# A change to a kernel

A Trainium2 kernel in Tile. Each change is traced through the code before it is run; then its result is given, and at the end why.

## The inputs

From the reference program:

~~~python
D_MODEL = 1024
BATCH = 1
SEQ = 256
DEPTH = 2
CHUNK = 64
RET_HEADS = 4
RET_QK_DIM = 256
RET_V_DIM = 512
RET_QK_W = RET_HEADS * RET_QK_DIM
RET_V_W = RET_HEADS * RET_V_DIM
ROPE_THETA = 10000.0
CONV_CH = D_MODEL
CONV_WIDTH = 31
MEM_LEN = 256
X_HEADS = 4
X_HEAD_DIM = D_MODEL // X_HEADS
FFN_DIM = 2816
FFN_CONV_WIDTH = 3
IN_SPLITS = (RET_QK_W, RET_QK_W, RET_V_W, RET_V_W, 2 * CONV_CH, 2 * D_MODEL)
IN_W = sum(IN_SPLITS)
RMS_EPS = 1e-6
LN_EPS = 1e-5
kernel_name = "hybrid_retention_conformer_stream_block"
_drawn_inputs = setup_inputs
def setup_inputs(seed: int = 0) -> dict:
    key = jax.random.key(seed)
    ks = iter(jax.random.split(key, 32))
    f32 = jnp.float32
    L, D = DEPTH, D_MODEL
    def w(shape, fan_in):
        return jax.random.normal(next(ks), shape, f32) * (fan_in ** -0.5)
    def gain(shape):
        return 1.0 + 0.02 * jax.random.normal(next(ks), shape, f32)
    def bias(shape):
        return 0.02 * jax.random.normal(next(ks), shape, f32)
    x = jax.random.normal(next(ks), (BATCH, SEQ, D), f32)
    mem = jax.random.normal(next(ks), (BATCH, MEM_LEN, D), f32)
    positions = jnp.broadcast_to(jnp.arange(SEQ, dtype=jnp.int32)[None, :], (BATCH, SEQ))
    return {
        "x": x,
        "mem": mem,
        "positions": positions,
        "norm_mix_g": gain((L, D)),
        "w_in": w((L, D, IN_W), D),
        "b_gate": bias((L, 2 * D)),
        "ret_gn_g": gain((L, RET_V_W)),
        "w_ret_out": w((L, RET_V_W, D), RET_V_W),
        "conv_dw_w": w((L, CONV_WIDTH, CONV_CH), CONV_WIDTH),
        "conv_dw_b": bias((L, CONV_CH)),
        "conv_ln_g": gain((L, CONV_CH)),
        "conv_ln_b": bias((L, CONV_CH)),
        "w_conv_out": w((L, CONV_CH, D), CONV_CH),
        "b_conv_out": bias((L, D)),
        "w_mix_out": w((L, D, D), D),
        "norm_xattn_g": gain((L, D)),
        "norm_mem_g": gain((L, D)),
        "w_xq": w((L, D, D), D),
        "w_xkv": w((L, D, 2 * D), D),
        "w_xo": w((L, D, D), D),
        "norm_ffn_g": gain((L, D)),
        "w_up": w((L, D, 2 * FFN_DIM), D),
        "ffn_dw_w": w((L, FFN_CONV_WIDTH, FFN_DIM), FFN_CONV_WIDTH),
        "ffn_dw_b": bias((L, FFN_DIM)),
        "w_down": w((L, FFN_DIM, D), FFN_DIM),
        "norm_final_g": gain((D,)),
    }
def setup_inputs(seed=0):
    import zlib
    import numpy as np
    out = dict(_drawn_inputs(seed))
    spreads = {}
    factors = {'b_gate': 8.0,
     'ret_gn_g': 5.891,
     'conv_dw_b': 2.724,
     'conv_ln_g': 4.966,
     'conv_ln_b': 5.858,
     'b_conv_out': 3.632,
     'norm_xattn_g': 8.0,
     'norm_mem_g': 8.0,
     'norm_ffn_g': 2.809,
     'ffn_dw_b': 4.129,
     'norm_final_g': 2.85}
    for name, (base, spread) in spreads.items():
        noise = np.random.default_rng([zlib.crc32(name.encode()), seed]).standard_normal(out[name].shape)
        drawn = base * np.exp(spread * noise) if base else spread * noise
        out[name] = __import__('jax').numpy.asarray(drawn.astype(out[name].dtype))
    for name, factor in factors.items():
        out[name] = (out[name] * factor).astype(out[name].dtype)
    return out
~~~

## The kernel

This version passes the check below.

~~~python
from contextlib import ExitStack
import concourse.bass as bass
import concourse.tile as tile
from concourse import mybir
from concourse._compat import with_exitstack
F32 = mybir.dt.float32
F32R = mybir.dt.float32r
I32 = mybir.dt.int32
AF = mybir.ActivationFunctionType
ALU = mybir.AluOpType
P = 128
D = 1024
KT = 8
N = 256
DEPTH = 2
HEADS = 4
TAPS = 31
FFN = 2816
FT = 22
CHUNK = 64
RMS_EPS = 1e-6
LN_EPS = 1e-5
MAGIC = 12582912.0
COLS = {}
_at = 0
for _n, _w in (("norm_mix_g", 8), ("b_gate", 16), ("ret_gn_g", 16), ("conv_dw_w", 8 * TAPS),
               ("conv_dw_b", 8), ("conv_ln_g", 8), ("conv_ln_b", 8), ("b_conv_out", 8),
               ("norm_xattn_g", 8), ("norm_mem_g", 8), ("norm_ffn_g", 8),
               ("ffn_dw_w", FT * 3), ("ffn_dw_b", FT)):
    COLS[_n] = (_at, _w)
    _at += _w
LAYER_COLS = _at
N_COLS = DEPTH * LAYER_COLS + 8
Q0, K0, V0, G0, C0, S0 = 0, 4, 8, 16, 24, 32
RAWS = 4
UNITS = 4
BLOCKS = 5
BANKS = 7
TEMPS = 8
ROT_BY = 20
CONV_END = 1
MEM_AT = 6
def by_token(x):
    return x.rearrange("p k n -> p (k n)").rearrange("p (t d) -> p t d", t=2)
class Split(tuple):
    def __new__(cls, tile):
        self = super().__new__(cls, (tile[:, :, 0, :], tile[:, :, 1, :]))
        self.tile = tile
        return self
def urgent(fn):
    def wrapped(self, *args, **kwargs):
        with self.tc.high_priority():
            return fn(self, *args, **kwargs)
    return wrapped
class Trunk:
    def __init__(self, ctx, tc, io):
        self.tc, self.nc, self.io = tc, tc.nc, io
        pool = lambda name, bufs, **kw: ctx.enter_context(tc.tile_pool(name=name, bufs=bufs, **kw))
        self.cp = pool("const", 1)
        self.wp = pool("weights", 3)
        self.bp = pool("blocks", 1)
        self.sp = pool("small", 2)
        self.pp = pool("psum", 1, space=bass.MemoryType.PSUM)
        self.steps = []
        self.uid = 0
        self.raws = {}
        self.streaming = False
        self.planned = 0
        self.background = []
    def nm(self, s):
        self.uid += 1
        return f"{s}_{self.uid}"
    def blocks(self, dt=F32):
        return self.bp.tile([P, 2, KT, N], dt, name=self.nm("blk"), tag="blk", bufs=BLOCKS)
    def block(self):
        return self.blocks()[:, 0]
    def halved(self):
        return Split(self.bp.tile([P, KT, 2, N], F32R, name=self.nm("blk"), tag="blk", bufs=BLOCKS))
    def small(self, shape, tag, dt=F32, bufs=2):
        return self.sp.tile([P] + list(shape), dt, name=self.nm(tag), tag=tag, bufs=bufs)
    def temp(self, dt=F32):
        return self.sp.tile([P, 2, N], dt, name=self.nm("t2"), tag="t2", bufs=TEMPS)
    def bank(self, tag="mm", bufs=BANKS):
        return self.pp.tile([P, 2, N], F32, name=self.nm(tag), tag=tag, bufs=bufs)
    def banks(self):
        return [self.bank(), self.bank()]
    def par(self, name, layer, j, w=1):
        at = COLS[name][0] + layer * LAYER_COLS + j
        return self.params[:, at:at + w]
    def step(self, fn, *units):
        self.steps.append((fn, units))
        self.planned += len(units)
    def pair(self, name, layer, c):
        src = self.io[name][layer, c]
        return (src, 0, KT, P), (src, 1024, KT, P)
    def token_pair(self, name, layer, c):
        src = self.io[name][layer, c]
        return (src, 0, 2, 512), (src, 1024, 2, 512)
    def fetch(self, src, parts=1):
        key = (src.tensor.name, src.offset)
        if key not in self.raws:
            raw = self.wp.tile([P, 2048], F32, name=self.nm("raw"), tag="raw", bufs=RAWS)
            n = src.shape[1] // parts
            for i in range(parts):
                self.nc.sync.dma_start(raw[:, i * n:i * n + n], src[:, i * n:i * n + n])
            self.raws[key] = raw
        return self.raws[key]
    def prepare(self, src, at, kt, cols):
        nc, n = self.nc, kt * cols
        raw = self.fetch(src)[:, at:at + n]
        hi = self.wp.tile([P, 1024], F32R, name=self.nm("whi"), tag="whi", bufs=UNITS)
        lo = self.wp.tile([P, 1024], F32R, name=self.nm("wlo"), tag="wlo", bufs=UNITS)
        nc.scalar.activation(hi[:, :n], raw, AF.Copy)
        nc.vector.tensor_tensor(lo[:, :n], raw, hi[:, :n].bitcast(F32), op=ALU.subtract)
        v = lambda t: t[:, :n].rearrange("p (k c) -> p k c", k=kt)
        return v(hi), v(lo)
    def run(self):
        units = [(i, u) for i, s in enumerate(self.steps) for u in s[1]]
        ready, nxt, done = {}, 0, 0
        for i, (fn, mine) in enumerate(self.steps):
            while self.streaming and nxt < len(units) and nxt < done + UNITS:
                c, u = units[nxt]
                ready.setdefault(c, []).append(self.prepare(*u))
                nxt += 1
            fn(*ready.pop(i, []))
            done += len(mine)
            for work in self.background if mine else ():
                items = work["items"]
                left = max(work["by"] - done, 0) // len(mine) + 1
                work["due"] = work["due"] + len(items) / left if items else 0.0
                while items and (work["due"] >= 1.0 or left == 1):
                    items.pop(0)()
                    work["due"] -= 1.0
    def spread_out(self, by):
        work = {"items": [], "by": by, "due": 0.0}
        self.background.append(work)
        return work
    def split(self, src, hi, lo):
        self.nc.scalar.activation(hi, src, AF.Copy)
        self.nc.vector.tensor_tensor(lo, src, hi.bitcast(F32), op=ALU.subtract)
    def feat(self, out, w, u, k0=0, first=True, last=True):
        (wh, wl), (uh, ul) = w, u
        kt = wh.shape[1]
        for k in range(kt):
            a, b = first and k == 0, last and k == kt - 1
            self.nc.tensor.matmul(out, wh[:, k, :], uh[:, k0 + k, :], start=a, stop=False)
            self.nc.tensor.matmul(out, wh[:, k, :], ul[:, k0 + k, :], start=False, stop=False)
            self.nc.tensor.matmul(out, wl[:, k, :], uh[:, k0 + k, :], start=False, stop=b)
    def wide(self, ps, w, u, first=True, last=True):
        kt = w[0].shape[1]
        for k in range(kt):
            self.nc.tensor.matmul(ps, w[0][:, k, :], u.tile[:, k], start=first and k == 0, stop=False)
            self.nc.tensor.matmul(ps[:, 0, :], w[1][:, k, :], u[0][:, k, :], start=False, stop=last and k == kt - 1)
    def wides(self, w, u):
        pair = self.banks()
        for f in range(2):
            self.wide(pair[f], w[f], u)
        return pair
    def add_up(self, pair):
        t = self.temp()
        for f, ps in enumerate(pair):
            self.nc.scalar.activation(t[:, f, :], ps[:, 1, :], AF.Copy)
            self.nc.vector.tensor_tensor(t[:, f, :], ps[:, 0, :], t[:, f, :], op=ALU.add)
        return t
    def tok(self, outs, ws, u, half):
        uh, ul = u
        for i, (wh, wl) in enumerate(ws):
            for j in range(2):
                k = 4 * half + 2 * i + j
                for t, out in enumerate(outs):
                    ts = slice(t * P, t * P + P)
                    mm = lambda a, b, p, q: self.nc.tensor.matmul(out, a[:, k, ts], b[:, j, :], start=p, stop=q)
                    mm(uh, wh, k == 0, False)
                    mm(uh, wl, False, False)
                    mm(ul, wh, False, k == KT - 1)
    def flat_banks(self):
        return [x.rearrange("p t n -> p (t n)") for x in self.banks()]
    def halves(self, x):
        t = self.temp()[:, 0, :]
        self.nc.vector.tensor_tensor(t, x[:, 0, :], x[:, 1, :], op=ALU.add)
        return t
    def tok_sum(self, parts):
        ps = self.bank("nrm", 1)
        for i in range(2):
            for j, t in enumerate(parts):
                self.nc.tensor.matmul(ps[:, 0, i:i + 1], t[:, i * P:i * P + P], self.ones[:, 0:1],
                                      start=j == 0, stop=j == len(parts) - 1)
        return ps
    def spread(self, pending):
        ps, col = pending
        for t in range(2):
            self.nc.tensor.matmul(ps[:, 1, t * P:t * P + P], col[:, t:t + 1].to_broadcast([P, P]), self.ident,
                                  start=True, stop=True)
        return ps[:, 1, :]
    def rsqrt(self, ps, eps):
        m, r = self.small([2], "rs_m"), self.small([2], "rs_r")
        self.nc.vector.tensor_scalar(m, ps[:, 0, 0:2], 1.0 / D, eps, op0=ALU.mult, op1=ALU.add)
        self.nc.gpsimd.tensor_tensor(r, m, self.mhalf, op=ALU.pow)
        return ps, r
    def ssq_add(self, k, n, h):
        nc, q = self.nc, self.temp()
        nc.scalar.activation(q[:, :n, :], h, AF.Square)
        last = self.gain == "final"
        if last and k >= 6:
            self.ssq += [q[:, i, :] for i in range(n)]
            return
        if k and n == 2:
            a = self.temp()
            nc.vector.tensor_tensor(a, self.ssq, q, op=ALU.add)
            q = a
        elif k:
            nc.vector.tensor_tensor(self.ssq[:, k % 2, :], self.ssq[:, k % 2, :], q[:, 0, :], op=ALU.add)
            q = self.ssq
        self.ssq = [self.halves(q)] if k + n == (6 if last else KT) else q
    def rms_scale(self):
        return self.rsqrt(self.tok_sum(self.ssq), RMS_EPS)
    def begin(self, gain=None):
        def fn():
            self.ssq, self.gain = None, gain
            if gain == "final":
                self.out = self.block()
            elif gain:
                self.early = self.halved()
        self.step(fn)
    def gained(self, k, n):
        nc = self.nc
        if self.gain == "final":
            for i in range(k, k + n):
                at = DEPTH * LAYER_COLS + i
                nc.scalar.activation(self.out[:, i, :], self.h[:, i, :], AF.Copy, scale=self.params[:, at:at + 1])
        elif self.gain:
            for i in range(k, k + n):
                hi, lo = (x[:, i, :] for x in self.early)
                g = self.par(*self.gain, i)
                nc.scalar.activation(hi, self.h[:, i, :], AF.Copy, scale=g)
                nc.vector.scalar_tensor_tensor(lo, self.h[:, i, :], g, hi.bitcast(F32), op0=ALU.mult,
                                               op1=ALU.subtract)
    def both(self, ps, w, u, midway=None):
        uh, ul = u
        for k in range(KT):
            if midway and k == KT // 2:
                midway()
            for f in range(2):
                (wh, wl), out = w[f], ps[:, f, :]
                a, b = k == 0 and f == 0, k == KT - 1
                mm = lambda x, y, a, b: self.nc.tensor.matmul(out, x[:, k, :], y[:, k, :], start=a, stop=b,
                                                              skip_group_check=True)
                mm(wh, uh, a, False)
                mm(wh, ul, False, False)
                mm(wl, uh, False, b)
    def each(self, ps, w, u, midway=None):
        for f in range(2):
            self.feat(ps[:, f, :], w[f], u)
            if midway and f == 0:
                midway()
    @urgent
    def scaled(self, ps):
        t = self.temp()
        self.nc.vector.tensor_tensor(t, ps, self.rstd.unsqueeze(1).to_broadcast([P, 2, N]), op=ALU.mult)
        return t
    def ahead(self, chunks, normalise):
        held = []
        def fn(*w, i, evac):
            ps = self.bank()
            held.append((ps, evac))
            midway = {1: self.scale_of_h, 2: normalise}.get(i)
            (self.each if i else self.both)(ps, w, self.early, midway)
            if i >= 2:
                for ps, evac in held:
                    evac(self.scaled(ps))
                held.clear()
        for i, (units, evac) in enumerate(chunks):
            self.step(lambda *w, i=i, evac=evac: fn(*w, i=i, evac=evac), *units)
    @urgent
    def scale_of_h(self):
        self.pending = self.rms_scale()
    @urgent
    def normalise(self, gname, layer):
        r = self.spread(self.pending)
        self.rstd = self.small([N], "rstd", bufs=1)
        self.nc.scalar.activation(self.rstd, r, AF.Copy)
        return self.normed(self.h, r, gname, layer)
    def normed(self, h, rstd, gname, layer):
        nc = self.nc
        s = self.halved()
        for j in range(KT // 2):
            u = self.temp()
            for i in range(2):
                k = 2 * j + i
                nc.vector.scalar_tensor_tensor(u[:, i, :], h[:, k, :], self.par(gname, layer, k),
                                               rstd, op0=ALU.mult, op1=ALU.mult)
            self.split(u, *(x[:, 2 * j:2 * j + 2, :] for x in s))
        return s
    @urgent
    def residual(self, banks, k):
        n = len(banks)
        h = self.h[:, k:k + n, :]
        for f, ps in enumerate(banks):
            for i in range(2):
                self.nc.vector.tensor_tensor(h[:, f, :], ps[:, i, :], h[:, f, :], op=ALU.add)
        self.ssq_add(k, n, h)
        self.gained(k, n)
    def setup(self):
        nc, io = self.nc, self.io
        const = lambda shape, name, dt=F32: self.cp.tile([P] + shape, dt, name=name)
        self.ones = const([P], "ones")
        nc.vector.memset(self.ones, 1.0)
        self.mhalf = const([2], "mhalf")
        nc.vector.memset(self.mhalf, -0.5)
        warm = self.small([1], "warm", bufs=1)
        nc.scalar.activation(warm, self.ones[:, 0:1], AF.Square)
        self.params = const([N_COLS], "params")
        self.h = const([KT, N], "h")
        self.ident = const([P], "ident")
        self.decay = const([HEADS, 384], "decay")
        self.freq, self.pos = const([1], "freq"), const([N], "pos", I32)
        self.cos, self.sin = const([N], "cos"), const([N], "sin")
        first, second, third = (self.pair("w_in", 0, c)[0][0] for c in (C0 + 4, C0, C0 + 5))
        def x(j):
            nc.sync.dma_start(self.h[:, 2 * j:2 * j + 2, :], io["x"][:, 2 * j * N:(2 * j + 2) * N])
        nc.sync.dma_start(self.params[:, :KT], io["params"][:, :KT])
        x(0)
        self.fetch(first, 2)
        x(1)
        x(2)
        x(3)
        self.fetch(second)
        nc.sync.dma_start(self.ident, io["ident"])
        self.fetch(third)
        nc.sync.dma_start(self.params[:, KT:], io["params"][:, KT:])
        nc.sync.dma_start(self.freq, io["freq"])
        nc.sync.dma_start(self.pos, io["pos"].partition_broadcast(P))
        nc.sync.dma_start(self.decay, io["decay"])
        self.begin(("norm_mix_g", 0))
        def split_first():
            for k in range(0, KT, 2):
                self.gained(k, 2)
            self.streaming = True
        def squares():
            for k in range(0, KT, 2):
                self.ssq_add(k, 2, self.h[:, k:k + 2, :])
        self.step(split_first)
        self.step(squares)
    def rotary_tables(self):
        nc, V = self.nc, self.nc.vector
        room = self.block()
        ang, lo, acc, r, f, g, r2, f2 = (room[:, i, :] for i in range(8))
        hi_r = self.small([N], "ang_h", F32R, bufs=1)
        hi = hi_r.bitcast(F32)
        def first():
            V.tensor_copy(f, self.pos)
            V.tensor_scalar(ang, f, self.freq, None, op0=ALU.mult)
            V.tensor_copy(hi_r, ang)
            V.tensor_tensor(lo, ang, hi, op=ALU.subtract)
            V.memset(acc, 0.0)
        def frac(f, r):
            V.tensor_scalar(r, f, MAGIC, MAGIC, op0=ALU.add, op1=ALU.subtract)
            V.tensor_tensor(f, f, r, op=ALU.subtract)
        def product(part, c, most, f, r):
            if most * c < 0.25:
                V.scalar_tensor_tensor(acc, part, c, acc, op0=ALU.mult, op1=ALU.add)
                return
            V.tensor_scalar(r, part, c, MAGIC, op0=ALU.mult, op1=ALU.add)
            V.tensor_scalar(r, r, MAGIC, None, op0=ALU.subtract)
            V.scalar_tensor_tensor(f, part, c, r, op0=ALU.mult, op1=ALU.subtract)
            if most * c >= 2.0 ** 22:
                frac(f, r)
            V.tensor_tensor(acc, acc, f, op=ALU.add)
        def waves():
            V.tensor_scalar(g, acc, 0.25, None, op0=ALU.add)
            frac(acc, r)
            frac(g, r2)
        def tables():
            nc.scalar.activation(self.sin, acc, AF.Sin, scale=TWO_PI)
            nc.scalar.activation(self.cos, g, AF.Sin, scale=TWO_PI)
        pieces = [first]
        for c in TURNS:
            pieces.append(lambda c=c: product(hi, c, 2.0 ** 31, f, r))
            pieces.append(lambda c=c: product(lo, c, 2.0 ** 19, f2, r2))
        return pieces + [waves, tables]
    def fetch_memory(self):
        raw = self.wp.tile([P, 2048], F32, name=self.nm("raw"), tag="raw", bufs=RAWS)
        self.nc.sync.dma_start(raw, self.io["mem"])
        self.mem_raw = raw.rearrange("p (k n) -> p k n", k=KT)
    def memory(self, layer):
        nc = self.nc
        m = self.mem_raw
        mine, self.gain = self.ssq, None
        for k in range(0, KT, 2):
            self.ssq_add(k, 2, m[:, k:k + 2, :])
        r = self.spread(self.rms_scale())
        self.ssq = mine
        self.mem = self.normed(m, r, "norm_mem_g", layer)
        self.xk = self.halved()
    def mem_k(self, layer, c):
        def fn(*w):
            pr = slice(2 * c, 2 * c + 2)
            pair = self.wides(w, self.mem)
            self.split(self.add_up(pair), self.xk[0][:, pr, :], self.xk[1][:, pr, :])
        self.step(fn, *self.pair("w_xkv", layer, c))
    def mem_v(self, layer, c):
        def fn(*w):
            if c == 0:
                t = self.blocks(F32R)
                self.xv = t[:, 0], t[:, 1]
            if c % 2 == 0:
                self.xv_ps = self.flat_banks()
            self.tok(self.xv_ps, w, self.mem, c % 2)
            if c % 2:
                at = slice(c // 2 * 512, c // 2 * 512 + 512)
                for t in range(2):
                    self.split(self.xv_ps[t], *(by_token(x)[:, t, at] for x in self.xv))
        self.step(fn, *self.token_pair("w_xkv", layer, 4 + c))
    def mixer(self, layer):
        nc, io, L = self.nc, self.io, layer
        X = {}
        X["taps"] = self.spread_out(0)
        def alloc_conv():
            t = self.blocks()
            X["c"], X["cc"] = t[:, 0], t[:, 1]
        def start():
            X["u"] = self.normalise("norm_mix_g", L)
        def in_step(c, evac):
            def fn(*w):
                ps = self.bank()
                for f in range(2):
                    self.feat(ps[:, f, :], w[f], X["u"])
                evac(ps)
            self.step(fn, *self.pair("w_in", L, c))
        def tap0(k):
            nc.scalar.activation(X["cc"][:, k, :], X["c"][:, k, :], AF.Identity,
                                 scale=self.par("conv_dw_w", L, k * TAPS + TAPS - 1),
                                 bias=self.par("conv_dw_b", L, k))
        def tap(k0, s):
            m = N - s
            t = self.small([4, N], "prod", bufs=2)
            for i in range(4):
                k = k0 + i
                nc.scalar.activation(t[:, i, :m], X["c"][:, k, :m], AF.Copy,
                                     scale=self.par("conv_dw_w", L, k * TAPS + TAPS - 1 - s))
            cc = X["cc"][:, k0:k0 + 4, s:]
            nc.vector.tensor_tensor(cc, cc, t[:, :, :m], op=ALU.add)
        def ev_b(ps):
            X["sb"] = self.temp()
            nc.scalar.activation(X["sb"], ps, AF.Sigmoid)
        def ev_a(ps, j):
            nc.vector.tensor_tensor(X["c"][:, 2 * j:2 * j + 2, :], ps, X["sb"], op=ALU.mult)
            tap0(2 * j)
            tap0(2 * j + 1)
            if j % 2:
                for s in range(1, TAPS):
                    X["taps"]["items"].append(lambda s=s: tap(2 * j - 2, s))
        self.step(alloc_conv)
        if L == 0:
            by = self.planned + ROT_BY
            self.step(lambda: self.spread_out(by)["items"].extend(self.rotary_tables()))
        in_b = lambda j: in_step(C0 + 4 + j, ev_b)
        in_a = lambda j: in_step(C0 + j, lambda ps: ev_a(ps, j))
        ahead = [(self.pair("w_in", L, C0 + 4 * (i % 2 == 0) + i // 2),
                  ev_b if i % 2 == 0 else lambda ps, j=i // 2: ev_a(ps, j)) for i in range(4)]
        self.ahead(ahead, start)
        for j in range(2, 4):
            in_b(j)
            in_a(j)
        def rot(ps, out):
            a, b = self.temp(), self.temp()
            bc = lambda t: t.unsqueeze(1).to_broadcast([P, 2, N])
            nc.vector.tensor_tensor(a, ps, bc(self.cos), op=ALU.mult)
            nc.vector.tensor_tensor(b, ps, bc(self.sin), op=ALU.mult)
            nc.vector.tensor_tensor(out[:, 0, :], a[:, 0, :], b[:, 1, :], op=ALU.subtract)
            nc.vector.tensor_tensor(out[:, 1, :], a[:, 1, :], b[:, 0, :], op=ALU.add)
        def scores(h):
            ps = self.bank().rearrange("p t n -> p (t n)")
            q, k = X["q", h], X["k", h]
            for t in range(2):
                nc.tensor.matmul(ps[:, 0:256], k[:, t, 0:128], q[:, t, :], start=t == 0, stop=t == 1)
            for t in range(2):
                nc.tensor.matmul(ps[:, 256:384], k[:, t, 128:256], q[:, t, 128:256],
                                 start=t == 0, stop=t == 1)
            X["s", h] = self.small([384], "sm")
            nc.vector.tensor_tensor(X["s", h], ps[:, 0:384], self.decay[:, h, :], op=ALU.mult)
        def attend(h):
            s, v = X["s", h], X["v", h]
            for n in range(2):
                ps = self.bank().rearrange("p t n -> p (t n)")
                nc.tensor.matmul(ps, s[:, n * P:n * P + P], v[:, 0, :], start=True, stop=n == 0)
                if n == 1:
                    nc.tensor.matmul(ps, s[:, 256:384], v[:, 1, :], start=False, stop=True)
                bs = self.small([6], "bs")
                nc.vector.bn_stats(bs, ps)
                mv = self.small([2], "mv")
                nc.vector.bn_aggr(mv, bs)
                ve = self.small([1], "ve")
                nc.vector.tensor_scalar(ve, mv[:, 1:2], LN_EPS, None, op0=ALU.add)
                rs = self.small([1], "rs")
                nc.gpsimd.tensor_tensor(rs, ve, self.mhalf[:, 0:1], op=ALU.pow)
                nm = self.small([1], "nmr")
                nc.vector.tensor_scalar(nm, mv[:, 0:1], rs, -1.0, op0=ALU.mult, op1=ALU.mult)
                o = self.temp().rearrange("p t n -> p (t n)")
                nc.scalar.activation(o, ps, AF.Identity, scale=rs, bias=nm)
                nc.vector.tensor_tensor(o, o, X["g", h][:, n, :], op=ALU.mult)
                X["o", h, n] = o
        def gate(h):
            pt = [self.bank() for _ in range(2)]
            for n in range(2):
                for f in range(4):
                    nc.tensor.transpose(pt[f // 2][:, f % 2, n * P:n * P + P],
                                        X["o", h, n][:, f * P:f * P + P], self.ident)
            hi, lo = X["y"][h // 2]
            r = (h % 2) * 4
            for f in range(4):
                src, gain = pt[f // 2][:, f % 2, :], self.par("ret_gn_g", L, 4 * h + f)
                yh, yl = hi[:, r + f, :], lo[:, r + f, :]
                nc.scalar.activation(yh, src, AF.Copy, scale=gain)
                nc.vector.scalar_tensor_tensor(yl, src, gain, yh.bitcast(F32), op0=ALU.mult, op1=ALU.subtract)
        def token_step(nm, at, fun, h, j):
            def fn(*w):
                if j == 0:
                    X[nm, "ps"] = self.flat_banks()
                self.tok(X[nm, "ps"], w, X["u"], j)
                if j:
                    X[nm, h] = self.small([2, 512], nm, bufs=1)
                    for t in range(2):
                        nc.scalar.activation(X[nm, h][:, t, :], X[nm, "ps"][t], fun)
            self.step(fn, *self.token_pair("w_in", L, at + 2 * h + j))
        v_step = lambda h, j: token_step("v", V0, AF.Copy, h, j)
        def ev_qk(nm, h):
            def fn(ps):
                X[nm, h] = self.small([2, N], nm, bufs=1)
                rot(ps, X[nm, h])
            return fn
        def alloc_y():
            X["y"] = self.halved(), self.halved()
        self.step(alloc_y)
        q = lambda h: in_step(Q0 + h, ev_qk("q", h))
        k = lambda h: in_step(K0 + h, ev_qk("k", h))
        g = lambda h: [token_step("g", G0, AF.Silu, h, j) for j in range(2)]
        do = lambda f, h: self.step(lambda: f(h))
        v_step(0, 0)
        v_step(0, 1)
        q(0)
        k(0)
        g(0)
        do(scores, 0)
        for h in range(1, HEADS):
            q(h)
            do(attend, 0) if h == 1 else None
            k(h)
            v_step(h, 0)
            do(gate, h - 1) if h > 1 else None
            v_step(h, 1)
            do(gate, 0) if h == 1 else None
            do(scores, h)
            g(h)
            do(attend, h)
        def alloc_gates():
            t = self.blocks()
            X["gt"] = t[:, 0], t[:, 1]
        self.step(alloc_gates)
        for j in range(8):
            def ev(ps, j=j):
                for i in range(2):
                    k = 2 * j + i
                    nc.scalar.activation(X["gt"][k // 8][:, k % 8, :], ps[:, i, :], AF.Sigmoid,
                                         bias=self.par("b_gate", L, k))
            in_step(S0 + j, ev)
            if j == 1:
                do(gate, 3)
        def conv_end():
            X["taps"]["by"] = self.planned - 1
            self.step(lambda: conv_norm(self))
        for f in range(KT):
            def fn(*w, f=f):
                if f % 2 == 0:
                    X["ps"] = self.banks()
                for b in range(2):
                    self.wide(X["ps"][f % 2], w[b], X["y"][b], first=b == 0, last=b == 1)
                if f % 2:
                    m = X["gt"][0][:, f - 1:f + 1, :]
                    nc.vector.tensor_tensor(m, self.add_up(X["ps"]), m, op=ALU.mult)
            self.step(fn, *self.pair("w_ret_out", L, f))
            if f == MEM_AT - 2:
                self.step(self.fetch_memory)
            if f == MEM_AT:
                self.step(lambda: self.memory(L))
            if f == CONV_END:
                conv_end()
        def pair_sum(b):
            x, y = (self.small([4, N], "prod", bufs=2) for _ in range(2))
            nc.vector.tensor_tensor(x, b[:, 0:4, :], b[:, 4:8, :], op=ALU.add)
            nc.vector.tensor_tensor(y[:, 0:2, :], x[:, 0:2, :], x[:, 2:4, :], op=ALU.add)
            return self.tok_sum([self.halves(y)])
        @urgent
        def conv_norm(self):
            cc, sq = X["cc"], X["c"]
            ps = pair_sum(cc)
            mu = self.small([2], "mu")
            nc.scalar.activation(mu, ps[:, 0, 0:2], AF.Copy, scale=1.0 / D)
            bc = lambda t: t.unsqueeze(1).to_broadcast([P, KT, N])
            nc.vector.tensor_tensor(cc, cc, bc(self.spread((ps, mu))), op=ALU.subtract)
            nc.scalar.activation(sq, cc, AF.Square)
            r = self.spread(self.rsqrt(pair_sum(sq), LN_EPS)).unsqueeze(1).to_broadcast([P, 2, N])
            X["z"] = self.halved()
            for j in range(KT // 2):
                pr = slice(2 * j, 2 * j + 2)
                nc.vector.tensor_tensor(cc[:, pr, :], cc[:, pr, :], r, op=ALU.mult)
                for k in range(2 * j, 2 * j + 2):
                    nc.scalar.activation(cc[:, k, :], cc[:, k, :], AF.Silu,
                                         scale=self.par("conv_ln_g", L, k),
                                         bias=self.par("conv_ln_b", L, k))
                self.split(cc[:, pr, :], *(x[:, pr, :] for x in X["z"]))
        def alloc_mm():
            X["mm"] = self.halved()
        self.step(alloc_mm)
        for j in range(4):
            def fn(*w, j=j):
                ps = self.add_up(self.wides(w, X["z"]))
                t = self.temp()
                for f in range(2):
                    k = 2 * j + f
                    nc.vector.scalar_tensor_tensor(t[:, f, :], ps[:, f, :], self.par("b_conv_out", L, k),
                                                   X["gt"][1][:, k, :], op0=ALU.add, op1=ALU.mult)
                pr = slice(2 * j, 2 * j + 2)
                m = X["gt"][0][:, pr, :]
                nc.vector.tensor_tensor(m, m, t, op=ALU.add)
                self.split(m, X["mm"][0][:, pr, :], X["mm"][1][:, pr, :])
            self.step(fn, *self.pair("w_conv_out", L, j))
        self.mem_k(L, 0)
        self.begin(("norm_xattn_g", L))
        for j in range(4):
            def fn(*w, j=j):
                self.residual(self.wides(w, X["mm"]), 2 * j)
            self.step(fn, *self.pair("w_mix_out", L, j))
    def cross(self, layer):
        nc, io, L = self.nc, self.io, layer
        X = {}
        @urgent
        def scale(self):
            X["r"] = self.small([2], "xr", bufs=1)
            nc.vector.tensor_scalar(X["r"], self.rms_scale()[1], 0.0625, None, op0=ALU.mult)
        self.mem_k(L, 1)
        def q_step(h):
            def fn(*w):
                X["q", h] = self.temp(F32R), self.temp(F32R)
                self.split(self.add_up(self.wides(w, self.early)), *X["q", h])
            self.step(fn, *self.pair("w_xq", L, h))
        def three(out, a, b, first, last):
            self.nc.tensor.matmul(out, a[0], b[0], start=first, stop=False)
            self.nc.tensor.matmul(out, a[0], b[1], start=False, stop=False)
            self.nc.tensor.matmul(out, a[1], b[0], start=False, stop=last)
        def scores(h):
            ps = self.bank()
            for t in range(2):
                for k in range(2):
                    three(ps[:, t, :], [x[:, k, t * P:t * P + P] for x in X["q", h]],
                          [x[:, 2 * h + k, :] for x in self.xk], k == 0, k == 1)
            mx = self.small([2], "mx")
            nc.vector.tensor_reduce(mx, ps, op=ALU.max, axis=mybir.AxisListType.X)
            nb = self.small([2], "nb")
            nc.vector.scalar_tensor_tensor(nb, mx, -1.0, X["r"], op0=ALU.mult, op1=ALU.mult)
            p = self.temp()
            sm = self.small([2], "smx")
            for t in range(2):
                nc.scalar.activation(p[:, t, :], ps[:, t, :], AF.Exp, scale=X["r"][:, t:t + 1],
                                     bias=nb[:, t:t + 1], accum_out=sm[:, t:t + 1])
            rc = self.small([2], "rc")
            nc.vector.reciprocal(rc, sm)
            for t in range(2):
                nc.vector.tensor_scalar(p[:, t, :], p[:, t, :], rc[:, t:t + 1], None, op0=ALU.mult)
            X["p", h] = p
        def turn(h):
            pt = self.bank()
            for t in range(2):
                for m in range(2):
                    nc.tensor.transpose(pt[:, m, t * P:t * P + P], X["p", h][:, t, m * P:m * P + P], self.ident)
            X["p", h] = self.temp(F32R), self.temp(F32R)
            self.split(pt, *X["p", h])
        def attend(h):
            s = X["p", h]
            if h == 0:
                X["o"] = self.halved()
            ps = self.bank()
            for f in range(2):
                at = slice(h * 256 + f * P, h * 256 + f * P + P)
                for m in range(2):
                    three(ps[:, f, :], [by_token(x)[:, m, at] for x in self.xv], [x[:, m, :] for x in s],
                          m == 0, m == 1)
            self.split(ps, X["o"][0][:, 2 * h:2 * h + 2, :], X["o"][1][:, 2 * h:2 * h + 2, :])
        do = lambda f, h: self.step(lambda: f(h))
        q_step(0)
        self.step(lambda: scale(self))
        self.mem_k(L, 2)
        q_step(1)
        do(scores, 0)
        self.mem_k(L, 3)
        q_step(2)
        do(scores, 1)
        q_step(3)
        do(scores, 2)
        self.mem_v(L, 0)
        do(turn, 0)
        do(scores, 3)
        self.mem_v(L, 1)
        do(attend, 0)
        do(turn, 1)
        self.mem_v(L, 2)
        do(attend, 1)
        do(turn, 2)
        self.mem_v(L, 3)
        do(turn, 3)
        do(attend, 2)
        do(attend, 3)
        self.begin(("norm_ffn_g", L))
        for j in range(4):
            def fn(*w, j=j):
                self.residual(self.wides(w, X["o"]), 2 * j)
            self.step(fn, *self.pair("w_xo", L, j))
    def ffn(self, layer):
        nc, io, L = self.nc, self.io, layer
        X = {}
        def start():
            X["u"] = self.normalise("norm_ffn_g", L)
            X["a"] = []
        ahead = []
        for j in range(FT // 2):
            def up(w):
                return self.add_up(self.wides(w, X["u"]))
            def gate(x, j):
                g = self.temp()
                wt = lambda k, i: self.par("ffn_dw_w", L, 3 * k + i)
                for f in range(2):
                    k = 2 * j + f
                    nc.scalar.activation(g[:, f, :], x[:, f, :], AF.Identity, scale=wt(k, 2),
                                         bias=self.par("ffn_dw_b", L, k))
                for s in (1, 2):
                    for f in range(2):
                        k = 2 * j + f
                        nc.vector.scalar_tensor_tensor(g[:, f, s:], x[:, f, :N - s], wt(k, 2 - s), g[:, f, s:],
                                                       op0=ALU.mult, op1=ALU.add)
                nc.scalar.activation(g, g, AF.Silu)
                X["g"] = g
            def val(ps, j):
                a = self.temp()
                nc.vector.tensor_tensor(a, ps, X["g"], op=ALU.mult)
                if j % 4 == 0:
                    X["a"].append(self.halved())
                hi, lo = X["a"][j // 4]
                pr = slice(2 * (j % 4), 2 * (j % 4) + 2)
                self.split(a, hi[:, pr, :], lo[:, pr, :])
            chunks = [(self.pair("w_up", L, 11 + j), lambda ps, j=j: gate(ps, j)),
                      (self.pair("w_up", L, j), lambda ps, j=j: val(ps, j))]
            if j < 2:
                ahead += chunks
            if j == 1:
                self.ahead(ahead, start)
            if j >= 2:
                for units, evac in chunks:
                    self.step(lambda *w, evac=evac: evac(up(w)), *units)
        self.begin(("norm_mix_g", L + 1) if L + 1 < DEPTH else "final")
        for f in range(KT):
            def fn(*w, f=f):
                if f % 2 == 0:
                    X["ps"] = self.banks()
                for b in range(3):
                    self.wide(X["ps"][f % 2], w[b], X["a"][b], first=b == 0, last=b == 2)
                if f >= KT - 2:
                    self.residual([X["ps"][f % 2]], f)
                elif f % 2:
                    self.residual(X["ps"], f - 1)
            most, rest = io["w_down"][L, f], io["w_down_rest"][L, f // 2]
            self.step(fn, (most, 0, KT, P), (most, 1024, KT, P), (rest, f % 2 * 768, 6, P))
    def final(self):
        def fn():
            nc = self.nc
            r = self.spread(self.rms_scale())
            y = self.block()
            for j in range(4):
                pr = slice(2 * j, 2 * j + 2)
                nc.vector.tensor_tensor(y[:, pr, :], self.out[:, pr, :], r.unsqueeze(1).to_broadcast([P, 2, N]),
                                        op=ALU.mult)
                queue = nc.scalar if j % 2 else nc.sync
                queue.dma_start(self.io["y"][:, 2 * j * N:(2 * j + 2) * N], y[:, pr, :])
        self.step(fn)
def _turns():
    from fractions import Fraction
    import math
    pi = Fraction(314159265358979323846264338327950288419716939937510, 10 ** 50)
    rest, out = 1 / (2 * pi), []
    for _ in range(5):
        e = math.floor(math.log2(float(rest)))
        q = Fraction(2) ** (e - 11)
        c = (rest // q) * q
        out.append(float(c))
        rest -= c
    return out
TURNS = _turns()
TWO_PI = 6.283185307179586
@with_exitstack
def trunk(ctx: ExitStack, tc, io):
    t = Trunk(ctx, tc, io)
    t.setup()
    for layer in range(DEPTH):
        t.mixer(layer)
        t.cross(layer)
        t.ffn(layer)
    t.final()
    t.run()
def kernel(x, mem, positions, norm_mix_g, w_in, b_gate, ret_gn_g, w_ret_out, conv_dw_w, conv_dw_b,
           conv_ln_g, conv_ln_b, w_conv_out, b_conv_out, w_mix_out, norm_xattn_g, norm_mem_g, w_xq,
           w_xkv, w_xo, norm_ffn_g, w_up, ffn_dw_w, ffn_dw_b, w_down, norm_final_g):
    import numpy as np
    import concourse.bacc as bacc
    from concourse.bass_utils import run_bass_kernel_spmd
    def cols_on_partitions(a):
        a = np.asarray(a)
        return a.reshape(N, KT, P).transpose(2, 1, 0).reshape(P, KT * N)
    def chunks(w, ks, cols, split=None):
        w = np.asarray(w)
        ll, kk, ff = w.shape
        w = w.reshape(ll, ks, P, ff // cols, cols // P, P)
        w = w.transpose(0, 3, 2, 4, 1, 5) if split is None else w.transpose(0, 3, 2, 1, 4, 5)
        return np.ascontiguousarray(w).reshape(ll, ff // cols, P, ks * cols)
    def token_chunks(w):
        w = np.asarray(w)
        ll, kk, ff = w.shape
        w = w.reshape(ll, 2, 4, P, ff // 512, 512).transpose(0, 4, 1, 3, 2, 5)
        return np.ascontiguousarray(w).reshape(ll, ff // 256, P, 2048)
    def mixed(w, a, b):
        w = np.asarray(w)
        parts = [chunks(w[:, :, :a], 8, 256), token_chunks(w[:, :, a:b])]
        if b < w.shape[2]:
            parts.append(chunks(w[:, :, b:], 8, 256))
        return np.concatenate(parts, axis=1)
    per_layer = dict(norm_mix_g=norm_mix_g, b_gate=b_gate, ret_gn_g=ret_gn_g, conv_dw_w=conv_dw_w,
                     conv_dw_b=conv_dw_b, conv_ln_g=conv_ln_g, conv_ln_b=conv_ln_b, b_conv_out=b_conv_out,
                     norm_xattn_g=norm_xattn_g, norm_mem_g=norm_mem_g, norm_ffn_g=norm_ffn_g,
                     ffn_dw_w=ffn_dw_w, ffn_dw_b=ffn_dw_b)
    blocks = []
    for layer in range(DEPTH):
        for name in COLS:
            a = np.asarray(per_layer[name])[layer]
            if a.ndim == 1:
                a = a.reshape(-1, P).T
            else:
                taps = a.shape[0]
                a = a.reshape(taps, -1, P).transpose(2, 1, 0).reshape(P, -1)
            blocks.append(a)
    blocks.append(np.asarray(norm_final_g).reshape(-1, P).T)
    params = np.ascontiguousarray(np.concatenate(blocks, axis=1))
    n = np.arange(N)
    visible = (n[None, :] // CHUNK) >= (n[:, None] // CHUNK)
    decay = np.zeros((P, HEADS, 384), np.float32)
    for h in range(HEADS):
        g = 1.0 - 2.0 ** (-5.0 - h)
        full = np.where(visible, g ** np.abs(n[None, :] - n[:, None]), 0.0) / 16.0
        decay[:, h, :256] = full[:128]
        decay[:, h, 256:] = full[128:, 128:]
    freq = (1.0 / (10000.0 ** (np.arange(0, 256, 2) / 256.0))).astype(np.float32).reshape(P, 1)
    arrays = {
        "x": cols_on_partitions(x), "mem": cols_on_partitions(mem),
        "pos": np.asarray(positions).reshape(-1), "params": params,
        "decay": decay, "ident": np.eye(P, dtype=np.float32), "freq": freq,
        "w_in": mixed(w_in, 2048, 6144), "w_ret_out": chunks(w_ret_out, 16, 128, "k"),
        "w_conv_out": chunks(w_conv_out, 8, 256), "w_mix_out": chunks(w_mix_out, 8, 256),
        "w_xq": chunks(w_xq, 8, 256), "w_xkv": mixed(w_xkv, 1024, 2048), "w_xo": chunks(w_xo, 8, 256),
        "w_up": chunks(w_up, 8, 256), "w_down": chunks(np.asarray(w_down)[:, :2048], 16, 128, "k"),
        "w_down_rest": chunks(np.asarray(w_down)[:, 2048:], 6, 256),
    }
    nc = bacc.Bacc("TRN2", target_bir_lowering=False, num_devices=1)
    io, feeds = {}, {}
    for name, a in arrays.items():
        a = np.ascontiguousarray(a)
        feeds[f"in_{name}_dram"] = a
        io[name] = nc.dram_tensor(f"in_{name}_dram", a.shape, mybir.dt.from_np(a.dtype), kind="ExternalInput").ap()
    io["y"] = nc.dram_tensor("out_0_dram", (P, KT * N), F32, kind="ExternalOutput").ap()
    with tile.TileContext(nc, schedule_with_timeline_sim=True) as tc:
        trunk(tc, io)
    r = run_bass_kernel_spmd(nc, [feeds], core_ids=[0])
    y = r.results[0]["out_0_dram"].reshape(P, KT, N).transpose(2, 1, 0)
    return np.ascontiguousarray(y).reshape(1, N, D)
~~~

## The check

Each version is built for the chip and then run in the instruction-level simulator with its race detector on. The run must end, and the outputs must be finite and agree with the reference within bounds. A version can fail by a data race, a semaphore race, a deadlock, NaN or inf, wrong values, a read of memory that it has not written, or a refusal by the build. The simulator fills memory that was never written with NaN and refuses most reads of bytes that still belong to an earlier tile. Tile gives a tile its slot at its first write; tiles of one tag take their slots in the order in which the code first writes them, while other ready work may be reordered; a deadlock over slots is found when the kernel is built. The race detector takes semaphore waits and drains, with what follows from them, as order. Queue order serves between TensorE's matmuls and transposes, except in the row-tile case below; on another engine it does not order a compute instruction's write after an earlier compute instruction's read, whatever the distance. It also counts as data races, when nothing orders them, two engines on one PSUM bank and 32-partition quadrant, reads included; two matmuls from different row tiles of one tiling mode into one bank and quadrant; and two Pool instructions in which different Q7 cores both read or both write the same 16 partitions, the cores being counted from each operand's start partition. A wait on an engine's compute instruction covers its earlier compute instructions. Most reads of SBUF or PSUM bytes last written under another tensor's name are refused, padding included.

## Change 1, to the kernel above

~~~diff
--- before.py
+++ after.py
@@ -35,9 +35,10 @@
 RAWS = 4
 UNITS = 4
 BLOCKS = 5
+WARM = 8
 BANKS = 7
 TEMPS = 8
-ROT_BY = 20
+ROT_BY = 18
 CONV_END = 1
 MEM_AT = 6
 def by_token(x):
@@ -264,7 +265,7 @@
             ps = self.bank()
             held.append((ps, evac))
             midway = {1: self.scale_of_h, 2: normalise}.get(i)
-            (self.each if i else self.both)(ps, w, self.early, midway)
+            (self.each if i else self.both)(ps, w or self.first, self.early, midway)
             if i >= 2:
                 for ps, evac in held:
                     evac(self.scaled(ps))
@@ -316,14 +317,17 @@
         self.freq, self.pos = const([1], "freq"), const([N], "pos", I32)
         self.cos, self.sin = const([N], "cos"), const([N], "sin")
         first, second, third = (self.pair("w_in", 0, c)[0][0] for c in (C0 + 4, C0, C0 + 5))
+        ps = self.bank("nrm", 1)
+        for _ in range(WARM):
+            nc.tensor.matmul(ps[:, 0, 0:P], self.ones, self.ones, start=True, stop=True)
         def x(j):
             nc.sync.dma_start(self.h[:, 2 * j:2 * j + 2, :], io["x"][:, 2 * j * N:(2 * j + 2) * N])
+        by_k = lambda t, j: t.rearrange("p (f n) -> p f n", f=2)[:, :, 2 * j * P:(2 * j + 2) * P]
+        raw = self.wp.tile([P, 2048], F32, name=self.nm("raw"), tag="raw", bufs=RAWS)
         nc.sync.dma_start(self.params[:, :KT], io["params"][:, :KT])
-        x(0)
-        self.fetch(first, 2)
-        x(1)
-        x(2)
-        x(3)
+        for j in range(4):
+            x(j)
+            nc.sync.dma_start(by_k(raw, j), by_k(first, j))
         self.fetch(second)
         nc.sync.dma_start(self.ident, io["ident"])
         self.fetch(third)
@@ -333,8 +337,13 @@
         nc.sync.dma_start(self.decay, io["decay"])
         self.begin(("norm_mix_g", 0))
         def split_first():
-            for k in range(0, KT, 2):
-                self.gained(k, 2)
+            t = self.blocks(F32R)
+            hi, lo = (t[:, i].rearrange("p k n -> p (k n)") for i in range(2))
+            for j in range(4):
+                self.gained(2 * j, 2)
+                self.split(by_k(raw, j), by_k(hi, j), by_k(lo, j))
+            v = lambda t: t.rearrange("p (f k c) -> p f k c", f=2, k=KT)
+            self.first = [(v(hi)[:, f], v(lo)[:, f]) for f in range(2)]
             self.streaming = True
         def squares():
             for k in range(0, KT, 2):
@@ -456,7 +465,7 @@
             self.step(lambda: self.spread_out(by)["items"].extend(self.rotary_tables()))
         in_b = lambda j: in_step(C0 + 4 + j, ev_b)
         in_a = lambda j: in_step(C0 + j, lambda ps: ev_a(ps, j))
-        ahead = [(self.pair("w_in", L, C0 + 4 * (i % 2 == 0) + i // 2),
+        ahead = [(self.pair("w_in", L, C0 + 4 * (i % 2 == 0) + i // 2) if i or L else (),
                   ev_b if i % 2 == 0 else lambda ps, j=i // 2: ev_a(ps, j)) for i in range(4)]
         self.ahead(ahead, start)
         for j in range(2, 4):
~~~

### Trace

1. The diff, in order.
   - Constants: `WARM = 8` is new. `ROT_BY` goes from 20 to 18.
   - `ahead`: the weights become `w or self.first`.
   - `setup`, matmuls: eight matmuls write a `nrm` PSUM bank from `self.ones`.
   - `setup`, loads: the first chunk now loads into a hand-made `raw` tile in four strided DMAs, interleaved with `x(j)`.
   - `split_first`: takes a `blk` tile `t` in F32R, splits the raw chunk into it and sets `self.first`.
   - `mixer`: the first ahead chunk of layer 0 carries no units.

2. Layout of the chunk. `chunks(w, 8, 256)` transposes to (layer, chunk, partition, f, k, c), so a row of 2048 is f(2) by k(8) by c(128). `by_k` views it as [P, 2, 1024] and takes `2 * j * P:(2 * j + 2) * P`. For j=0 that is columns 0:256 of each f, which is k=0,1. For j=2 it is 512:768, k=4,5. For j=3 it is 768:1024, k=6,7. The four pieces cover all 2048 columns once, with the same shape [P, 2, 256] on the DRAM and SBUF sides. Partition stays in dim 0, and the last dim is contiguous.

3. Does the split fill every byte of `t` that a matmul reads? `hi` and `lo` are `t[:, 0]` and `t[:, 1]`, each [P, 8, 256], flattened to 2048. `split` writes `by_k(hi, j)` through ScalarE and `by_k(lo, j)` through VectorE, four times, so both halves are full. `v` reshapes 2048 into f=2, k=8, c=128, and `[:, f]` gives [P, 8, 128]. `both` takes `x[:, k, :]`, a [128, 128] stationary operand, F32R as before. At f=1, k=7 that is flat columns 1920:2048, written at j=3. The values equal those `prepare` made: a rounded copy and raw minus that copy. Source and destination are both SBUF, a legal place for these two engines.

4. Who supplies `w`? In layer 0 at i=0 the units are `()`, so `ready.pop(i, [])` gives `[]`, `fn` gets an empty tuple, and `w or self.first` picks the list of two pairs. `split_first` is an earlier step, so the attribute is set. At layer 1, i=0, `if i or L` keeps the pair, and w holds two entries. Every i≥1 keeps its pair too. No stale weights reach layer 1.

5. Are the streamed units still matched to steps? `streaming` becomes true inside `split_first`. At the `squares` step `done` is 0, and four units are prepared: two of C0 and two of C0+5. Both chunks were fetched in `setup` under their keys. Step i=0 has no units, so `done` stays 0. Step i=1 pops C0's two and `done` becomes 2; before i=2, units 4 and 5 are prepared into the slots of units 0 and 1, whose readers are step i=1's matmuls, already written. `whi`/`wlo` with four slots hold.

6. `raw` slots, four. First writes in order: the hand-made one, `second`, `third`, then the next fetch. The hand-made tile's last reader is the split at j=3, which depends only on DMAs. It is absent from `self.raws`, but nothing else asks for w_in[0, C0+4], so no second key reads a lost tile.

7. Does the rotary work still finish before `rot` reads `self.cos`? The steps with units before q(0) are three ahead chunks, four convolution chunks and two v steps: nine steps, 18 units. `by` is 0 + 18. After i=1 `done` is 2 and `left` = 16 // 2 + 1 = 9; the 13 items give 1.44 due, so one is popped. After `v_step(0, 1)` `done` is 18 and `left` is 1, so everything remaining is popped. Then q(0) runs. The finish falls at the same step as before: 20 against ten unit-carrying steps then, 18 against nine now. The taps' `by` is `self.planned - 1`, shifted along with `done`.

8. Can the extra `blk` tile exhaust the five slots? First writes in code order: `early` (gained, j=0), `t` (split, j=0), the rotary room (after i=1), `u` (normalise, midway of i=2), the convolution tile (`ev_a` at the end of i=2). That makes five, all placed without waiting. The sixth is y0 at `gate(0)`, the seventh y1 at `gate(2)`.
   - `t` was last read by the matmuls of i=0.
   - `early` was last read at i=3.
   - The room was last read by the Sin activations before q(0).
   All three free on work written earlier that needs neither y0 nor y1. y0 and y1 take two of these slots, leaving one for the gates: live then are u, convolution, y0, y1 and gates, five. The next, `mem` after f=6, needs a slot: u, last read by the S0 steps, frees it. `xk` is next written at `mem_k(L, 0)`, and z at `conv_norm` before it; y0, y1 and the convolution tile release as in the former sequence, since `t` is long gone. No cycle over slots appears.

9. SBUF growth: `t` shares tag `blk`, 2·8·256·4 = 16384 bytes, the same size as its peers, and raw keeps its tag. No new slots exist.

10. The eight matmuls. `self.ones` [P, 128] F32 is memset on VectorE before them in the code, so Tile's dependency orders the write first. Output `ps[:, 0, 0:P]` is 128 columns, 512 bytes, within one bank, on 128 partitions, with `start=True, stop=True` each. All eight cover the full array, so there are no differing row tiles, and the Trainium skill's PSUM page says matmul writes land in issue order. Nobody reads this tile.

11. Does it disturb the later `nrm` user? `tok_sum` makes a new tile of that tag in the one slot, first written by TensorE after the warm tile's release, whose only accessors are these matmuls. Its columns are written with `start=j == 0`, which overwrites, so the leftover 128.0 values and set bits do not add in. `rsqrt` reads `ps[:, 0, 0:2]`, both columns freshly written. `spread` writes `ps[:, 1, ...]` in full before its read. Banks stay 7 + 1.

12. Are the params ready for `gained`? `self.params[:, :KT]` is loaded first, and `norm_mix_g` of layer 0 is columns 0 to 7. `self.h` pieces 2j, 2j+1 come from `x(j)`. Tile tracks both reads against the DMAs, as it does `by_k(raw, j)` against its own four writes. Scheduling order of these cannot expose unwritten bytes.

13. Weighing: no fault was met. The riskiest new access is the `blk` tile `t` held beside `early`, room, `u` and the convolution tile. It is closed by `BLOCKS = 5` and by its last read in the i=0 `both`, before y0's first write. The second riskiest, the strided split, is closed by `by_k` covering k=0 to 7 for both f. The version is expected to build, run and agree.

Verdict before the run: it passes the check (chance of passing: 93 in 100).

### Result

The version passed the check.

## Why change 1 passed

A near version read memory that it had not written, or went out of bounds:

~~~text
RuntimeError: Attempt to read data for sbuf tensor cos_82 (id: 15) accessed memory that's uninitialized
~~~

From that version to this one:

~~~diff
--- before.py
+++ after.py
@@ -39,5 +39,5 @@
 BANKS = 7
 TEMPS = 8
-ROT_BY = 20
+ROT_BY = 18
 CONV_END = 1
 MEM_AT = 6
~~~

The fragile place is the deadline of the rotary tables. `run` forces the last items out only when `left == 1`, and `done` advances by `len(mine)`, so a step without units does not count. With `if i or L else ()`, the steps before q(0) carry units in 3 ahead chunks, 4 convolution chunks and 2 v steps: 9 × 2 = 18. `ROT_BY = 18` therefore gives `left == 1` right after `v_step(0, 1)`, and `tables`, which writes `self.sin` and `self.cos`, is placed before q(0).

In the near version `ROT_BY = 20`. At `done` 18, `left` is 2 // 2 + 1 = 2 and items remain. The flush comes at `done` 20, after q(0)'s `fn` has called `rot`. That is the message about `cos_82`; it does not name the reader, which is likely `nc.vector.tensor_tensor(a, ps, bc(self.cos), op=ALU.mult)`. A dependency cannot order a read after a write that the code places later. Before the change, 4 + 4 + 2 = 10 unit-carrying steps gave 20 at the same point. The deciding rule is the code's own counting, together with the check's ban on unwritten reads.

On a chip. No chip run of this version is shown, and a pass in the simulator leaves that open.

The trace in hindsight. Step 7 decided it: nine unit-carrying steps, 18 units, flush before q(0). Step 13 ranked the `blk` tile as riskiest, although the near version broke at the table deadline.

Step 8 is false in "The next, `mem` after f=6, needs a slot: u". The next `blk` tile after the gates is `z`, written by `conv_norm` after f=1. `z` can take u's slot, and `mem` the convolution tile's. Its "`xk` is next written at `mem_k(L, 0)`" also skips `mm`, a `blk` tile that the `w_conv_out` steps write first. The conclusion of no cycle stands, and the successful build settles that doubt. The run also settles the strided split and the layer-0 weights, as far as the simulator goes.

To carry over. When a change removes streamed units from early steps, recount every deadline held in units, such as `ROT_BY`, against the last unit-carrying step before the first reader of what the background work writes.
